# A change to a kernel

A Trainium2 kernel in raw Bass. Each change is traced through the code before it is run; then its result is given, and at the end why.

## The inputs

From the reference program:

~~~python
D_MODEL = 1024
BATCH = 1
SEQ = 512
DEPTH = 1
DEC_BATCH = 8
DEC_SEQ = 1
PAST_LEN = 2048
PAGE_SIZE = 128
HEAD_DIM = 64
N_HEADS = 8
N_KV_HEADS = 2
GROUP = N_HEADS // N_KV_HEADS
ATTN_WIDTH = N_HEADS * HEAD_DIM
KV_WIDTH = N_KV_HEADS * HEAD_DIM
POOL_WIDTH = D_MODEL - ATTN_WIDTH
POOL_WINDOWS = (2, 4, 8, 16)
POOL_GROUP = POOL_WIDTH // len(POOL_WINDOWS)
POOL_BUF = max(POOL_WINDOWS) - 1
IN_WIDTH = ATTN_WIDTH + 2 * KV_WIDTH + POOL_WIDTH
WINDOW = 128
ATTN_BLOCK = 128
N_BUCKETS = 32
MAX_EXACT = 16
REL_MAX_DIST = 128
N_EXPERTS = 32
TOP_K = 4
D_FF = D_MODEL
SWIGLU_LIMIT = 7.0
SWIGLU_ALPHA = 1.702
MOE_BLOCK = 128
EPS = 1e-6
NEG_INF = -1e30
kernel_name = "hybrid_swa_pool_moe_adaln_step"
_drawn_inputs = setup_inputs
def setup_inputs(seed: int = 0) -> dict:
    key = jax.random.key(seed)
    ks = jax.random.split(key, 26)
    def nrm(k, shape, scale):
        return jax.random.normal(k, shape, jnp.float32) * scale
    W_BUF = min(WINDOW, PAST_LEN)
    D = D_MODEL
    return {
        'x_prompt': nrm(ks[0], (BATCH, SEQ, D), 1.0),
        'x_sample': nrm(ks[1], (DEC_BATCH, DEC_SEQ, D), 1.0),
        'cache_k': nrm(ks[2], (DEPTH, DEC_BATCH, W_BUF, N_KV_HEADS, HEAD_DIM), 1.0),
        'cache_v': nrm(ks[3], (DEPTH, DEC_BATCH, W_BUF, N_KV_HEADS, HEAD_DIM), 1.0),
        'state_pool': nrm(ks[4], (DEPTH, DEC_BATCH, POOL_BUF, POOL_WIDTH), 1.0),
        'c_prompt': nrm(ks[5], (BATCH, D), 1.0),
        'c_sample': nrm(ks[6], (DEC_BATCH, D), 1.0),
        'rel_bias': nrm(ks[7], (N_BUCKETS, N_HEADS), 0.5),
        'norm_mix': 1.0 + nrm(ks[8], (DEPTH, D), 0.1),
        'w_ada': nrm(ks[9], (DEPTH, D, 6 * D), D ** -0.5),
        'b_ada': nrm(ks[10], (DEPTH, 6 * D), 0.02),
        'w_in': nrm(ks[11], (DEPTH, D, IN_WIDTH), D ** -0.5),
        'q_norm': 1.0 + nrm(ks[12], (DEPTH, HEAD_DIM), 0.1),
        'k_norm': 1.0 + nrm(ks[13], (DEPTH, HEAD_DIM), 0.1),
        'sinks': nrm(ks[14], (DEPTH, N_HEADS), 1.0),
        'w_pool': nrm(ks[15], (DEPTH, len(POOL_WINDOWS), POOL_GROUP, POOL_GROUP), POOL_GROUP ** -0.5),
        'pool_scale': 0.5 + nrm(ks[16], (DEPTH, POOL_WIDTH), 0.1),
        'w_out': nrm(ks[17], (DEPTH, D, D), D ** -0.5),
        'norm_ffn': 1.0 + nrm(ks[18], (DEPTH, D), 0.1),
        'w_router': nrm(ks[19], (DEPTH, D, N_EXPERTS), D ** -0.5),
        'b_router': nrm(ks[20], (DEPTH, N_EXPERTS), 0.01),
        'w1': nrm(ks[21], (DEPTH, N_EXPERTS, D, 2 * D_FF), D ** -0.5),
        'b1': nrm(ks[22], (DEPTH, N_EXPERTS, 2 * D_FF), 0.01),
        'w2': nrm(ks[23], (DEPTH, N_EXPERTS, D_FF, D), D_FF ** -0.5),
        'b2': nrm(ks[24], (DEPTH, N_EXPERTS, D), 0.01),
    }
def setup_inputs(seed=0):
    import zlib
    import numpy as np
    out = dict(_drawn_inputs(seed))
    spreads = {}
    factors = {'b1': 8.0, 'b2': 8.0}
    for name, (base, spread) in spreads.items():
        noise = np.random.default_rng([zlib.crc32(name.encode()), seed]).standard_normal(out[name].shape)
        drawn = base * np.exp(spread * noise) if base else spread * noise
        out[name] = __import__('jax').numpy.asarray(drawn.astype(out[name].dtype))
    for name, factor in factors.items():
        out[name] = (out[name] * factor).astype(out[name].dtype)
    return out
~~~

## The kernel

This version passes the check below. Parts that the changes do not touch are left out, as marked.

~~~python
from contextlib import ExitStack
import numpy as np
import concourse.bass as bass
from concourse import mybir
from concourse.alu_op_type import AluOpType as ALU
ACT = mybir.ActivationFunctionType
AX_X = mybir.AxisListType.X
F32, F32R, BF16, I32, U32 = (mybir.dt.float32, mybir.dt.float32r, mybir.dt.bfloat16, mybir.dt.int32,
                             mybir.dt.uint32)
P = 128
D = 1024
SEQ, NS = 512, 8
# ... lines 13 to 18 left out
NE, TOPK, DFF = 32, 4, 1024
LIMIT, ALPHA, EPS, NEG = 7.0, 1.702, 1e-6, -1e30
TP = SEQ // P
# ... lines 22 to 30 left out
ORDER = "CCBBCBDDADDBBCCDADCBDDADCBCBCBDD"
PINNED = 2
SPLIT = "AB"
CAP = {"A": 256, "B": 128, "C": 64, "D": 32}
ROWS_PER = {"A": 1, "B": 1, "C": 2, "D": 4}
HALVES = {"A": 4, "B": 2, "C": 1, "D": 1}
# ... lines 37 to 50 left out
BB = counted([2 if c == "A" else 1 for c in ORDER])
GATHERED = [16 * sum(2 if c == "A" else 1 for c in ORDER[p % 2:p + 1:2]) for p in range(NE)]
def pe_order():
    units = []
    for p in range(NE + 1):
        up = [(p, u) for u in range(W1_UNITS)] if p < NE else []
        down = [(p - 1, u) for u in range(W1_UNITS, UNITS)] if p else []
        cut = 4 if p < NE and ORDER[p] == "A" else W1_UNITS
# ... lines 59 to 65 left out
for after, unit in zip(FREED, LOADS[RING:]):
# ... lines 67 to 71 left out
def unit_dmas(p, u):
    return 2 if u < W1_UNITS and ORDER[p] == "A" else 1
# ... lines 74 to 303 left out
def head(nc, m):
# ... lines 305 to 454 left out
    def load_unit(sp, e, p, u):
# ... lines 456 to 463 left out
        elif ORDER[p] == "A":
# ... lines 465 to 474 left out
    with nc.Block() as block:
# ... lines 476 to 712 left out
        def _(act):
# ... lines 714 to 718 left out
            def norm_x(t):
# ... lines 720 to 729 left out
                nc.scalar.activation(m.rstd[0:R, t:t + 1], m.ssq[0:R, t:t + 1], ACT.Sqrt, scale=1.0 / D,
                                     bias=m.eps[0:R, :]).then_inc(s.rms_ready, 1)
                act.wait_ge(s.rstd_ready, t + 1)
                nc.scalar.activation(m.xn[0:R, t % 2, :], m.xs[0:R, t, :], ACT.Copy,
                                     scale=m.rstd[0:R, t:t + 1]).then_inc(s.xn_ready, 1)
# ... lines 735 to 762 left out
            for t in range(TT):
# ... lines 764 to 768 left out
                if t:
                    act.wait_ge(s.hss_ready, t)
                nc.scalar.activation(m.sq[0:R, 0:512], zq[0:R, :], ACT.Square).then_inc(s.sq_ready, 1)
                nc.scalar.activation(m.sq[0:R, 512:640], zk[0:R, 0:KVW], ACT.Square).then_inc(s.sq_ready, 1)
                nc.scalar.copy(m.vt[0:R, t, :], zk[0:R, KVW:2 * KVW]).then_inc(s.vt_ready, 1)
                act.wait_ge(s.hss_ready, t + 1)
                if t:
                    act.wait_ge(s.qk_ready, t)
                nc.scalar.activation(m.hrs[0:R, :], m.hss[0:R, :], ACT.Sqrt, scale=1.0 / HD,
                                     bias=m.eps[0:R, :]).then_inc(s.hrms_ready, 1)
                if t:
                    take_qT(t - 1)
            take_qT(TP)
            for g in range(4):
                act.wait_ge(s.u_ready, g + 1)
                if not g:
                    act.wait_ge(s.pad_ready, 3)
                nc.scalar.copy(m.U[:, g, BUF:], bank[4 + g][:]).then_inc(s.U_ready, 1)
            def exps(t, heads):
                if not heads[0]:
                    act.wait_ge(s.sm_ready, t + 1)
                    if t:
                        act.wait_ge(s.o_ready, t)
                c0 = 0 if t else P
                for h in heads:
                    row = m.Pb[t % 2][:, h, c0:]
                    e = nc.scalar.activation(row, row, ACT.Exp, bias=m.negm[:, h:h + 1], accum_out=m.den[:, h:h + 1])
                    if h % 2:
                        e.then_inc(s.p_ready, 1)
                if heads[-1] == NH - 1:
                    nc.scalar.activation(m.esink[:], m.esink[:], ACT.Exp).then_inc(s.e_ready, 1)
            def take_PT(t, pairs):
                for j in pairs:
                    act.wait_ge(s.pt_tr, 4 * t + j + 1)
                    if 4 * t + j >= 2:
                        act.wait_ge(s.pv_done, 4 * t + j - 1)
                    if t:
                        nc.scalar.copy(m.PT[:, j % 2, :], bank[j % 2][:]).then_inc(s.pt_ev, 1)
                    else:
                        nc.scalar.copy(m.PT[:, j % 2, :].rearrange("p (a b n) -> p a b n", a=2, b=2)[:, :, 1, :],
                                       bank[j % 2][:].rearrange("p (a b n) -> p a b n", a=2, b=2)[:, :, 1, :]
                                       ).then_inc(s.pt_ev, 1)
            def take_attn(t):
                act.wait_ge(s.at_tr, t + 1)
                nc.scalar.copy(m.mixT[:, 0:4, tok(t)],
# ... lines 814 to 822 stand in the diff
                if t < TP - 1:
                    exps(t + 1, range(4 if t else 0, NH))
                act.wait_ge(s.pm_ready, t + 1)
                nc.scalar.activation(m.mixT[:, 4 + t, 0:SEQ], bank[4][:], ACT.Copy,
                                     scale=m.vecsT[:, 8 + t:9 + t]).then_inc(s.pm_done, 1)
            take_attn(TP - 1)
            act.wait_ge(s.pms_ready, 1)
            for g in range(4):
                nc.scalar.activation(m.mixT[:, 4 + g, SEQ:TOK], bank[2][:, g * NS:(g + 1) * NS], ACT.Copy,
                                     scale=m.vecsT[:, 8 + g:9 + g]).then_inc(s.pms_done, 1)
            def squares(t):
                R, n = ROWS[t], TURN.index(t)
                act.wait_ge(s.x1_ready, n + 1)
                if n:
                    act.wait_ge(s.ss2_ready, n)
                nc.scalar.activation(m.junk[0:R, :], m.xs[0:R, t, :], ACT.Square,
                                     accum_out=m.ss2[0:R, t:t + 1]).then_inc(s.ss2_ready, 1)
                act.wait_ge(s.ss2_ready, n + 1)
                nc.scalar.activation(m.rs2[0:R, t:t + 1], m.ss2[0:R, t:t + 1], ACT.Sqrt, scale=1.0 / D,
                                     bias=m.eps[0:R, :]).then_inc(s.rms2_ready, 1)
            def take_h2T(t):
                n = TURN.index(t)
                for half in range(2):
                    act.wait_ge(s.h2_tr, 2 * n + half + 1)
                    if n and not half:
                        act.wait_ge(s.rt_ready, n)
                    nc.scalar.copy(m.h2T[:, 4 * half:4 * half + 4, 0:ROWS[t]],
                                   bank[half][:].rearrange("p (k n) -> p k n", k=4)[:, :, 0:ROWS[t]]
                                   ).then_inc(s.h2T_ready, 1)
            def store_rows(t):
                n = TURN.index(t)
                act.wait_ge(s.h2_ready, n + 1)
                act.dma_start(m.h2d[tok(t), :], m.h2[0:ROWS[t], n % 2, :]).then_inc(h2_free[n % 2], 16)
                act.dma_start(y_rows(o, t), m.xs[0:ROWS[t], t, :]).then_inc(m.x1_last, 16)
            def gate_exps(t):
                R = ROWS[t]
                act.wait_ge(s.gate_in, TURN.index(t) + 1)
                nc.scalar.activation(m.ge[0:R, t, :], m.logits[0:R, t, :], ACT.Exp, bias=m.gmax[0:R, t:t + 1])
                nc.scalar.activation(m.v8[0:R, t, 0:TOPK], m.v8[0:R, t, 0:TOPK], ACT.Exp, bias=m.gmax[0:R, t:t + 1],
                                     accum_out=m.gsum[0:R, t:t + 1]).then_inc(s.gate_exp, 1)
            warmed = [0]
            def table(function):
                if warmed[0]:
                    act.wait_ge(s.warm, warmed[0])
                warmed[0] += 1
# ... lines 868 to 1173 left out
        def _(pe):
# ... lines 1175 to 1249 left out
                    mm(bank[6][0:64, 0:P + 1], m.rel64[:].rearrange("p b h -> p (b h)"), m.oh_s[:], start=True,
                       stop=True).then_inc(s.bias64_tr, 1)
                    pe.wait_ge(s.bias64_ready, 1)
                if t == TP:
                    pe.wait_ge(s.h_ready, KC + 1)
                if t == TP:
                    pe.wait_ge(s.mr_ready, 4)
                    for k in range(KC):
                        for g in range(4):
                            last = mm(bank[3][32 * g:32 * g + R, 0:320], m.hT[:, k, tok(t)],
                                      m.w_in[:, k, 320 * g:320 * g + 320], start=(k == 0), stop=(k == KC - 1))
                    last.then_inc(s.z_ready, 1)
                    turn_qk(t - 1)
                    continue
                if t >= 2:
                    pe.wait_ge(s.qk_ready, t - 1)
                    pe.wait_ge(s.vt_ready, t - 1)
                for k in range(KC):
                    if not t:
                        if not k % 2:
                            bias_line(k)
                            bias_line(k + 1)
                        pe.wait_ge(win_in[k // 2], 16)
                        pe.wait_ge(s.h_ready, k + 1)
                    mm(bank[b][0:R, :], m.hT[:, k, tok(t)], m.w_in[:, k, 0:512], start=(k == 0), stop=(k == KC - 1))
                    last = mm(bank[b + 1][0:R, 0:256], m.hT[:, k, tok(t)], m.w_in[:, k, 512:768], start=(k == 0),
                              stop=(k == KC - 1))
                last.then_inc(s.z_ready, 1)
                if t:
                    turn_qk(t - 1)
            for g in range(4):
                if not g % 2:
                    pe.wait_ge(s.vt_ready, 3 + g // 2)
                    pe.wait_ge(s.qk_ready, 3 + g // 2)
                for k in range(KC):
                    last = mm(bank[4 + g][:], m.w_in[:, k, 768 + g * P:768 + (g + 1) * P], m.hT[:, k, 0:SEQ],
                              start=(k == 0), stop=(k == KC - 1))
                last.then_inc(s.u_ready, 1)
            turn_qk(TP)
            pe.wait_ge(s.us_rows, 2)
            for g in range(4):
                last = tr(bank[3][:, g * NS:(g + 1) * NS], m.uslast[:, g * P:(g + 1) * P], m.ident[0:NS, 0:NS])
            last.then_inc(s.us_tr, 1)
            pe.wait_ge(s.qT_ready, TT)
            pe.wait_ge(s.small_in, 12 * 16)
# ... lines 1295 to 1305 stand in the diff
                        pe.wait_ge(s.U_ready, j + 1)
                    if not j and t >= 2:
                        pe.wait_ge(s.pm_done, t - 1)
                    if j == 3 and t >= 2:
                        pe.wait_ge(s.mr_ready, 2 * t + 2)
                    g, odd = j // 2, j % 2
                    half = slice(64 * odd, 64 * odd + 64)
                    for a in range(2):
                        last = mm(bank[4 + j][:, a * 256 + c0:a * 256 + 256], m.qT[half, 2 * g + a, tok(t)],
                                  m.kT[half, g, t * P - P + c0:t * P + P], start=True, stop=True)
                    last.then_inc(s.sc_ready, 1)
            def turn_P(t, j):
                pe.wait_ge(s.p_ready, 4 * t + j + 1)
                if 4 * t + j >= 2:
                    pe.wait_ge(s.pt_ev, 4 * t + j - 1)
                else:
                    pe.wait_ge(s.spT_ready, 1)
                    pe.wait_ge(s.kT_ready, TT)
                for a in range(2):
                    for kb in range(0 if t else 1, 2):
                        last = tr(bank[j % 2][:, (2 * a + kb) * P:(2 * a + kb + 1) * P],
                                  m.Pb[t % 2][:, 2 * j + a, kb * P:(kb + 1) * P], m.ident[:])
                last.then_inc(s.pt_tr, 1)
            def values(t, j):
                pe.wait_ge(s.pt_ev, 4 * t + j + 1)
                if not j:
                    if t:
                        pe.wait_ge(s.at_ev, t)
                    else:
                        pe.wait_ge(s.Us_ready, 1)
                for a in range(2):
                    h = 2 * j + a
                    g = h // GROUP
                    for kb in range(0 if t else 1, 2):
                        last = mm(bank[3][:, h * HD:(h + 1) * HD], m.PT[:, j % 2, (2 * a + kb) * P:(2 * a + kb + 1) * P],
                                  m.vt[:, t - 1 + kb, g * HD:(g + 1) * HD], start=(kb == (0 if t else 1)),
                                  stop=(kb == 1))
                last.then_inc(s.pv_done, 1)
            def turn_attn(t):
                pe.wait_ge(s.attn_ready, t + 1)
                for c in range(4):
                    last = tr(bank[3][:, c * P:(c + 1) * P], m.attn[:, c * P:(c + 1) * P], m.ident[:])
                last.then_inc(s.at_tr, 1)
# ... lines 1349 to 1362 stand in the diff
                turn_P(t, 2)
                values(t, 1)
                turn_P(t, 3)
                ada(4 * t + 10)
                pe.wait_ge(s.pooled, t + 1)
                pe.wait_ge(s.sc_used, 4 * min(t + 2, TP))
                if t:
                    pe.wait_ge(s.pm_done, t)
                mm(bank[4][:], m.w_pool[:, t, :], m.dT[:], start=True, stop=True).then_inc(s.pm_ready, 1)
                values(t, 2)
                ada(4 * t + 11)
                values(t, 3)
            turn_attn(TP - 1)
            pe.wait_ge(s.newkv_in, 32)
            pe.wait_ge(s.sc_used, 4 * TP)
            pe.wait_ge(s.pt_ev, 4 * TP)
            for half in range(2):
                for b in range(4):
                    last = tr(bank[(6, 1)[half]][:, b * P:(b + 1) * P], m.Kc[:, 4 * half + b, :], m.ident[:])
                last.then_inc(s.kc_tr, 1)
            for g in range(4):
                last = tr(bank[0][0:BUF, g * P:(g + 1) * P], m.U[:, g, SEQ:SEQ + BUF], m.ident[:])
            last.then_inc(s.ur_tr, 1)
            pe.wait_ge(s.wout_in, 64)
            pe.wait_ge(s.pm_done, 4)
            pe.wait_ge(s.at_ev, TP)
            def sample_scores():
                pe.wait_ge(s.dTs_ready, 4)
                pe.wait_ge(s.mr_ready, CHUNKS)
                for g in range(4):
                    last = mm(bank[2][:, g * NS:(g + 1) * NS], m.w_pool[:, g, :], m.dTs[:, g, :], start=True, stop=True)
                last.then_inc(s.pms_ready, 1)
                pe.wait_ge(s.kcT_ready, 2)
                pe.wait_ge(s.qs_ready, NH)
                pe.wait_ge(s.ur_ready, 1)
                for b in range(NS):
                    for g in range(NKV):
                        c = (b * NKV + g) * GROUP
                        last = mm(bank[1 - g][:, c:c + GROUP], m.KcT[64 * g:64 * g + 64, b, :], m.qsT[64 * g:64 * g + 64, g, b, :],
                                  start=True, stop=True)
                last.then_inc(s.s_sc, 1)
            def sample_values():
                pe.wait_ge(s.s_pts, 1)
                for b in range(NS):
                    for g in range(NKV):
# ... lines 1408 to 1498 left out
def experts(nc, m):
# ... lines 1500 to 1511 left out
    bias_used, out_ev, scat_done = sem("b12_used"), sem("out_ev"), sem("scat_done")
# ... lines 1513 to 1516 left out
    sample_step, sample_ready, scat_sample, scaled = (sem(n) for n in ("sample_step", "sample_ready", "scat_sample",
# ... lines 1518 to 1528 left out
    def blocks(c):
        return 2 if c == "A" else 1
# ... lines 1531 to 1538 left out
    def gate_up(c, h):
        if c == "A":
# ... lines 1541 to 1547 left out
    def out_banks(c, b):
        if c == "A" and b:
# ... lines 1550 to 1562 left out
    def act_place(c, h):
        if c == "A":
# ... lines 1565 to 1569 left out
    with nc.Block() as block:
        @block.sync
        def _(sp):
# ... lines 1573 to 1600 left out
            sp.wait_ge(unit_used, extra * UNITS + ALL_USED)
            sp.wait_ge(scat_sample, extra * 16 + 16 * BB[NE])
            sp.dma_start(m.yfs[:], by_64(m.sums)).then_inc(sums_in, 16)
            sp.wait_ge(f_ready, 1)
            sp.wait_ge(scat_done, extra * 16 + 16 * BB[NE])
            sp.dma_start(by_64(y_rows(o, TP)), m.yfs[:]).then_inc(f_out, 16)
            sp.wait_ge(f_out, 16)
        @block.gpsimd
        def _(gp):
            limit = {n: gp.to_reg(TOK * n - 1) for n in (1, 2, 4)}
            y_limit = {n: gp.to_reg(SEQ * n - 1) for n in (1, 2, 4)}
            sums_limit = {n: gp.to_reg(NS * n - 1) for n in (1, 2, 4)}
            def load_bias(e, buf):
                gp.dma_start(m.bt[buf], m.bd[ds(e), :, :].rearrange("e r c -> (e r) c")).then_inc(bias_in[buf], 16)
            def bias(p):
                if p < NE:
                    if p >= BIAS_BUFS:
                        gp.wait_ge(bias_used, p - BIAS_BUFS + 1)
                    load_bias(experts_of[p], p % BIAS_BUFS)
            def copy_columns(e, buf):
                gp.tensor_copy(m.pcol[:, buf, :], m.posm[:, ds(e), :].rearrange("p e t -> p (e t)")).then_inc(pc_ready, 1)
                gp.tensor_copy(m.pb[:, buf].rearrange("p t w -> p (t w)"),
                               m.found[:, ds(e), :, :].rearrange("p e t w -> p (e t w)")).then_inc(pc_ready, 1)
            def pick(p, e):
                if p >= 4:
                    gp.wait_ge(i_done, p - 2)
                copy_columns(e, p % 4)
            def pick_static(p):
                if p < NE:
                    experts_of[p] = gp.value_load(m.eid[0:1, p:p + 1], min_val=0, max_val=NE - 1)
                    pick(p, experts_of[p])
            def gather(p):
                if p >= NE:
                    return
                n = ROWS_PER[ORDER[p]]
                gp.wait_ge(idx_ready, p + 1)
                if p >= 2:
                    gp.wait_ge(tx_tr, HB[p - 1])
                for b in range(blocks(ORDER[p])):
                    gp.indirect_dma_start(m.xg[p % 2][:, b, 0:D // n], None, h2d_of[n],
                                          bass.IndirectOffsetOnAxis(ap=m.slot_tok[:, p % 6, b:b + 1], axis=0),
                                          bounds_check=limit[n], oob_is_err=False).then_inc(xg_in[p % 2], 16)
            def scatter_samples(p):
                n = ROWS_PER[ORDER[p]]
                gp.wait_ge(sample_ready, p + 1)
# ... lines 1646 to 1653 stand in the diff
                                          compute_op=ALU.add).then_inc(scat_sample, 16)
            def scatter(p):
                n = ROWS_PER[ORDER[p]]
# ... lines 1657 to 1664 stand in the diff
                    gp.indirect_dma_start(y_of[n],
                                          bass.IndirectOffsetOnAxis(ap=m.slot_tok[:, p % 6, b:b + 1], axis=0),
                                          scaled_rows(p, b), None, bounds_check=y_limit[n], oob_is_err=False,
                                          compute_op=ALU.add).then_inc(scat_done, 16)
            experts_of = [0] * NE
            bias(0)
            gp.wait_ge(xg_init, 1)
            gather(0)
            gp.wait_ge(gates_ready, 1)
            experts_of[1] = 1
            pick(1, 1)
            gp.wait_ge(xg_init, 2)
            gather(1)
            bias(1)
            gp.wait_ge(eid_ready, 1)
            for p in range(2, 4):
                pick_static(p)
            gp.wait_ge(xg_init, 3)
# ... lines 1683 to 1692 stand in the diff
                e = gp.value_load(m.eid[0:1, ds(x + NE)], min_val=0, max_val=NE - 1)
                gp.wait_ge(bias_used, x + NE)
                gp.sem_inc(gathers, 1)
                load_bias(e, 0)
                gp.wait_ge(i_done, x + (NE + 1))
                gp.tensor_copy(m.bcol[:], m.base[:, ds(x)]).then_inc(pc_ready, 1)
                copy_columns(e, 0)
                gp.wait_ge(idx_ready, x + (NE + 1))
                gp.wait_ge(tx_tr, x * 2 + HB[NE])
                gp.sem_inc(gathers, 1)
                gp.indirect_dma_start(m.xg[0][:, 0, :], None, m.h2d,
                                      bass.IndirectOffsetOnAxis(ap=m.slot_tok[:, 0, 0:1], axis=0),
                                      bounds_check=limit[1], oob_is_err=False).then_inc(xg_in[0], 16)
                gp.wait_ge(out_ev, x + (BB[NE] + 1))
                gp.wait_ge(scat_sample, x * 16 + 16 * BB[NE])
                gp.sem_inc(stores, 1)
                gp.indirect_dma_start(m.sums, bass.IndirectOffsetOnAxis(ap=m.slot_sample[:, 0, 0:1], axis=0),
                                      m.ost[:], None, bounds_check=sums_limit[1], oob_is_err=False,
                                      compute_op=ALU.add).then_inc(scat_sample, 16)
                gp.wait_ge(scaled, x + (BB[NE] + 1))
                gp.wait_ge(scat_done, x * 16 + 16 * BB[NE])
                gp.sem_inc(stores, 1)
                gp.indirect_dma_start(y, bass.IndirectOffsetOnAxis(ap=m.slot_tok[:, 0, 0:1], axis=0),
                                      m.ost[:], None, bounds_check=y_limit[1], oob_is_err=False,
                                      compute_op=ALU.add).then_inc(scat_done, 16)
                gp.wait_ge(scat_done, x * 16 + 16 * (BB[NE] + 1))
            gp.wait_ge(extra_ready, 1)
            extras(gp, one)
        @block.scalar
        def _(act):
            def take_x(c, g, buf, before, split):
                k, n = x_place(c, g)
                to = (m.xTh if split else m.xT)[buf]
                act.wait_ge(tx_tr, before + g + 1)
                nc.scalar.copy(to[:, k:k + n, :].rearrange("p k n -> p (k n)"), bank[6][:, 0:n * P]).then_inc(x_ev, 1)
            def take_act(c, h, before, split):
                k, n = act_place(c, h)
                to = m.aTh if split else m.aT
                act.wait_ge(ta_tr, before + h + 1)
                nc.scalar.activation(to[:, k:k + n, :].rearrange("p k n -> p (k n)"), bank[7][:, 0:n * P],
                                     ACT.Copy, scale=1.0 / ALPHA).then_inc(a_ev, 1)
            def swish(c, h, before):
                gate = gate_up(c, h)[2]
                act.wait_ge(gmin_ready, before + h + 1)
                nc.scalar.activation(gate, gate, ACT.Silu, scale=ALPHA).then_inc(silu_ready, 1)
            def gated(p):
# ... lines 1739 to 1742 left out
                for b in range(blocks(c)):
                    k = BB[p] + b
                    if k and not b and p < NE - 1:
                        act.wait_ge(scat_done, 16 * k)
                    outs = out_banks(c, b)
                    for n, src in enumerate(outs):
                        w = src.shape[-1]
                        done = nc.scalar.activation(out_rows(p, b)[:, n * w:(n + 1) * w], src, ACT.Copy,
                                                    scale=m.slot_gate[:, p % 6, b:b + 1])
                    done.then_inc(out_ev, 1)
# ... lines 1753 to 1769 left out
            def last_act(p, n):
                if p >= 0:
                    c = ORDER[p]
                    h = (2 if c == "A" else 0) + n
# ... lines 1774 to 1778 left out
            for p in range(NE):
                c = ORDER[p]
                if c == "A":
# ... lines 1782 to 1815 left out
            def one(x):
# ... lines 1817 to 1823 left out
                act.wait_ge(scat_done, x * 16 + 16 * BB[NE])
                for n, src in enumerate(out_banks("B", 0)):
                    done = nc.scalar.activation(m.ost[:, n * 512:(n + 1) * 512], src, ACT.Copy,
                                                scale=m.slot_gate[:, 0, 0:1])
                done.then_inc(out_ev, 1)
# ... lines 1829 to 1831 left out
        def _(v):
# ... lines 1833 to 1838 left out
                return m.rows[:, at:at + n]
            def one_hot(p):
                if p >= NE:
                    return
                c = ORDER[p]
                parts = ROWS_PER[c]
                n = CAP[c]
                if p:
                    v.wait_ge(pc_ready, 2 * p)
                    v.wait_ge(i_done, p + 1)
                at, slot = m.pcol[:, p % 4, :] if p else m.posm[:, 0, :], row(C_SLOT, n)
                if parts == 1:
                    v.tensor_tensor(m.oh[:, :, 0:n], at.unsqueeze(2).to_broadcast([P, TT, n]),
                                    slot.unsqueeze(1).to_broadcast([P, TT, n]), ALU.is_equal).then_inc(oh_ready, 1)
                else:
                    shape = [P, TT, parts, n]
                    v.tensor_tensor(m.oh[:, :, 0:P].rearrange("p t (q n) -> p t q n", q=parts),
                                    at.unsqueeze(2).unsqueeze(3).to_broadcast(shape),
                                    slot.unsqueeze(1).unsqueeze(2).to_broadcast(shape),
                                    ALU.is_equal).then_inc(oh_ready, 1)
            def indices(p):
                if p >= NE:
                    return
                c = ORDER[p]
                n, b = ROWS_PER[c], blocks(c)
                v.wait_ge(i_done, p + 2 if p else 1)
                if p >= 6:
                    v.wait_ge(scat_done, 16 * BB[p - 5])
                slots(n, b, p % 6, p + 1)
            def slots(n, b, buf, count):
                found = bank[6][:, 0:5 * b].rearrange("p (b w) -> p b w", w=5)
                v.tensor_reduce(m.slot_raw[:, 0:b], found[:, :, 0:2], AX_X, ALU.add).then_inc(idx_step, 1)
                if count > 1:
                    v.tensor_reduce(m.slot_gate[:, buf, 0:b], found[:, :, 2:5], AX_X, ALU.add)
                v.wait_ge(idx_step, count)
                v.tensor_scalar(m.slot_tok[:, buf, 0:b], m.slot_raw[:, 0:b], float(n),
                                m.offs[:, n // 2:n // 2 + 1], ALU.mult, ALU.add).then_inc(idx_ready, 1)
                v.tensor_scalar(m.sample_row[:, 0:b], m.slot_raw[:, 0:b], float(n),
                                m.offs[:, 3 + n // 2:4 + n // 2], ALU.mult, ALU.add).then_inc(sample_step, 1)
                v.wait_ge(sample_step, count)
                v.scalar_tensor_tensor(m.slot_sample[:, buf, 0:b], m.sample_row[:, 0:b], -64.0, m.sample_row[:, 0:b],
                                       ALU.mult, ALU.max).then_inc(sample_ready, 1)
            def scale(p):
                if p < 0:
                    return
# ... lines 1884 to 1894 stand in the diff
                                               m.gf[part, w * q:w * q + w], ALU.mult)
                    last.then_inc(scaled, 1)
            def limit(c, h, before, first):
                g, u, gate, up = gate_up(c, h)
                v.wait_ge(act_ready, before + first)
                v.tensor_scalar(gate, g, LIMIT, None, ALU.min).then_inc(gmin_ready, 1)
                v.wait_ge(ta_tr, before + first)
                v.tensor_scalar(up, u, LIMIT, -LIMIT, ALU.min, ALU.max).then_inc(gu_free, 1)
            def glu(c, h, before):
                _, _, gate, up = gate_up(c, h)
                v.wait_ge(gu_free, before + h + 1)
                v.wait_ge(silu_ready, before + h + 1)
                v.scalar_tensor_tensor(up, up, 1.0, gate, ALU.add, ALU.mult).then_inc(act_ready, 1)
            def swiglu(p, first, place):
                c = ORDER[p]
                v.wait_ge(unit_used, place)
                if p >= 2 and ORDER[p - 2] == "A" and c in "AB":
                    v.wait_ge(scat_done, 16 * BB[p - 1])
                if c in SPLIT:
                    limit(c, first, HB[p], first)
                    low_to(place + 2)
                    limit(c, first + 1, HB[p], first)
                    glu(c, first, HB[p])
                    glu(c, first + 1, HB[p])
                else:
                    limit(c, 0, HB[p], 0)
                    low_to(place + 2)
                    glu(c, 0, HB[p])
            low_count = [0]
            def low_to(place):
                while low_count[0] < len(SPLIT_UNITS) and USED[SPLIT_UNITS[low_count[0]]] <= place:
                    n = low_count[0]
                    slot = SLOT[SPLIT_UNITS[n]]
                    for h in range(2):
                        half = slice(h * D, (h + 1) * D)
                        v.wait_ge(hi_done, 2 * n + h + 1)
                        v.tensor_tensor(m.rawr[slot][:, half], m.raw[:, slot, half],
                                        m.hi[:, (2 * n + h) % HI, :].bitcast(F32), ALU.subtract).then_inc(lo_done, 1)
                    low_count[0] += 1
            def low_x(p, g):
                if p < NE and ORDER[p] in SPLIT and g < HALVES[ORDER[p]]:
                    k, n = x_place(ORDER[p], g)
                    v.wait_ge(x_ev, HB[p] + g + 1)
                    v.tensor_tensor(m.xTl[p % 2][:, k:k + n, :].rearrange("p k n -> p (k n)"), bank[6][:, 0:n * P],
                                    m.xTh[p % 2][:, k:k + n, :].bitcast(F32).rearrange("p k n -> p (k n)"),
# ... lines 1940 to 1947 left out
            def last_act(p, n):
                low_act(p, (2 if ORDER[p] == "A" else 0) + n)
# ... lines 1950 to 1989 left out
                step(v.tensor_tensor(ge, ge, m.mask[:, 3:5, :], ALU.mult))
                step(v.tensor_tensor(ge, ge, m.gsum[:, 3:5].unsqueeze(2).to_broadcast(both), ALU.mult))
                step(v.tensor_copy(g1, ge))
                step(v.tensor_tensor(ge, ge, g1, ALU.subtract))
                step(v.tensor_copy(g2, ge))
                step(v.tensor_tensor(ge, ge, g2, ALU.subtract))
                v.tensor_copy(g3, ge).then_inc(gates_ready, 1)
            one_hot(0)
            v.memset(m.xg[0][:, 0, 0:512], 0.0).then_inc(xg_init, 1)
            indices(0)
            gates()
            v.memset(m.xg[1][:, 0, 0:512], 0.0).then_inc(xg_init, 1)
            v.wait_ge(i_done, 2)
            v.tensor_reduce(m.slot_gate[:, 0, 0:1], bank[6][:, 8:11].unsqueeze(1), AX_X, ALU.add).then_inc(gates_ready, 1)
            one_hot(1)
            indices(1)
            ranks()
            v.memset(m.xg[1][:, 0, 512:D], 0.0)
            v.memset(m.xg[0][:, 0, 512:D], 0.0)
            v.memset(m.xg[0][:, 1, :], 0.0).then_inc(xg_init, 1)
            one_hot(2)
            for p in range(NE):
                c = ORDER[p]
                if c == "A":
                    low_to(USED[p, 0] + 2)
                    last_act(p - 1, 0)
                    low_to(USED[p, 1] + 2)
                    last_act(p - 1, 1)
                    low_to(USED[p, 2] + 1)
                    indices(p + 2)
                    low_to(USED[p, 3])
                    one_hot(p + 3)
                    low_to(USED[p, 3] + 1)
                    scale(p - 2)
                    swiglu(p, 0, USED[p, 3])
                    low_to(USED[p, 4] + 2)
                    low_act(p, 0)
                    low_to(USED[p, 5] + 2)
                    low_act(p, 1)
                    low_to(USED[p, 7] + 1)
                    swiglu(p, 2, USED[p, 7])
                    continue
                low_to(USED[p, 1] + 2)
                last_act(p - 1, 0)
                low_to(USED[p, 2] + 1)
# ... lines 2035 to 2044 stand in the diff
                swiglu(p, 0, USED[p, 7])
                if p == ORDER.index("A") - 2:
                    extra_passes()
            low_to(ALL_USED)
            last_act(NE - 1, 0)
            last_act(NE - 1, 1)
            scale(NE - 2)
            scale(NE - 1)
            def one(x):
                v.wait_ge(pc_ready, x * 3 + (2 * NE + 1))
                v.scalar_tensor_tensor(m.oh[:, :, 0:P], m.pcol[:, 0, :].unsqueeze(2).to_broadcast([P, TT, P]), m.bcol[:, 0:1],
                                       row(C_SLOT, P).unsqueeze(1).to_broadcast([P, TT, P]), ALU.subtract,
                                       ALU.is_equal).then_inc(oh_ready, 1)
                v.wait_ge(i_done, x + (NE + 2))
                v.wait_ge(scat_done, x * 16 + 16 * BB[NE])
                slots(1, 1, 0, x + (NE + 1))
                v.wait_ge(unit_used, x * UNITS + (ALL_USED + W1_UNITS))
                for h in range(2):
                    limit("B", h, x * 2 + HB[NE], 0)
                for h in range(2):
                    glu("B", h, x * 2 + HB[NE])
                v.wait_ge(scat_sample, x * 16 + 16 * (BB[NE] + 1))
                v.tensor_tensor(m.ost[:], m.ost[:], m.gf[:], ALU.mult).then_inc(scaled, 1)
            v.wait_ge(extra_ready, 1)
            extras(v, one)
            v.wait_ge(last_in, 2 * 16)
            v.wait_ge(sums_in, 16)
            v.tensor_tensor(m.yfs[:], m.yfs[:], m.gfs[:], ALU.mult).then_inc(f_scaled, 1)
            v.wait_ge(f_scaled, 1)
            v.tensor_tensor(m.yfs[:], m.yfs[:], m.xfs[:], ALU.add).then_inc(f_ready, 1)
        @block.tensor
        def _(pe):
            tr = nc.tensor.transpose
            def mm(out, lhsT, rhs, start=False, stop=False):
                return nc.tensor.matmul(out, lhsT, rhs, start=start, stop=stop, skip_group_check=True)
            def find(c, table, w=5):
                for b in range(blocks(c)):
                    for t in range(TT):
                        last = mm(bank[6][:, 5 * b:5 * b + w], m.oh[:, t, b * P:(b + 1) * P], table[:, t, 0:w],
                                  start=not t, stop=t == TP)
                last.then_inc(i_done, 1)
            def find_slots(p):
                if p < NE:
                    pe.wait_ge(oh_ready, p + 1)
                    if p > 1:
# ... lines 2090 to 2119 left out
            def up_bias(c, j, bias):
                if c == "A":
# ... lines 2122 to 2182 left out
            def three(banks, high, low, hi, lo, stop):
                for n in range(2):
                    mm(banks[n], high, hi[:, 512 * n:512 * n + 512])
                for n in range(2):
                    mm(banks[n], high, lo[:, 512 * n:512 * n + 512])
                for n in range(2):
                    last = mm(banks[n], low, hi[:, 512 * n:512 * n + 512], stop=stop)
                return last
            def split_unit(p, u):
                c, n, slot = ORDER[p], NTH[p, u], SLOT[p, u]
                for h in range(2):
# ... lines 2194 to 2200 left out
                    elif c == "A":
# ... lines 2202 to 2219 left out
            def down(p):
# ... lines 2221 to 2223 left out
                if p:
                    pe.wait_ge(out_ev, BB[p])
# ... lines 2226 to 2233 left out
            def turn_last_act(p, n):
                if p >= 0:
                    c = ORDER[p]
                    h = (2 if c == "A" else 0) + n
# ... lines 2238 to 2252 left out
            for p in range(NE):
# ... lines 2254 to 2257 left out
                if p >= 2 and ORDER[p - 2] == "A" and c in "AB":
                    pe.wait_ge(out_ev, BB[p - 1])
# ... lines 2260 to 2263 left out
                if c == "A":
# ... lines 2265 to 2297 left out
            def one(x):
# ... lines 2299 to 2309 left out
                pe.wait_ge(out_ev, x + BB[NE])
# ... lines 2311 to 2381 left out
~~~

## The check

Each version is built for the chip and then run in the instruction-level simulator with its race detector on. The run must end, and the outputs must be finite and agree with the reference within bounds. A version can fail by a data race, a semaphore race, a deadlock, NaN or inf, wrong values, a read of memory that it has not written, or a refusal by the build. The simulator fills memory that was never written with NaN and refuses most reads of bytes that still belong to an earlier tile.

## Change 1, to the kernel above

~~~diff
--- before.py
+++ after.py
@@ -814,9 +814,10 @@
                                bank[3][:].rearrange("p (k n) -> p k n", k=4)).then_inc(s.at_ev, 1)
             exps(0, range(NH))
             for t in range(TP):
+                take_PT(t, (0, 1))
                 if t:
                     take_attn(t - 1)
-                take_PT(t, (0, 1, 2))
+                take_PT(t, (2,))
                 if 0 < t < TP - 1:
                     exps(t + 1, range(0, 4))
                 take_PT(t, (3,))
@@ -1295,11 +1296,11 @@
             for g in range(4):
                 last = tr(bank[0][:, g * 120:(g + 1) * 120], m.sp[:, g * P:(g + 1) * P], m.ident[0:120, 0:120])
             last.then_inc(s.sp_tr, 1)
-            def score(t):
+            def score(t, banks=range(4)):
                 c0 = 0 if t else P
                 pe.wait_ge(s.qT_ready, t + 1)
                 pe.wait_ge(s.kT_ready, t + 1)
-                for j in range(4):
+                for j in banks:
                     if t:
                         pe.wait_ge(s.sc_used, 4 * (t - 1) + j + 1)
                     else:
@@ -1349,14 +1350,16 @@
             score(0)
             for t in range(TP):
                 if t + 1 < TP:
-                    score(t + 1)
+                    score(t + 1, range(3 if t else 4))
                 ada(4 * t + 8)
                 if not t:
                     ada(4 * t + 9)
                 turn_P(t, 0)
+                if 0 < t < TP - 1:
+                    score(t + 1, (3,))
+                turn_P(t, 1)
                 if t:
                     turn_attn(t - 1)
-                turn_P(t, 1)
                 if t:
                     ada(4 * t + 9)
                 values(t, 0)
@@ -1646,8 +1649,8 @@
                 for b in range(blocks(ORDER[p])):
                     k = BB[p] + b
                     gp.wait_ge(out_ev, k + 1)
-                    if k:
-                        gp.wait_ge(scat_sample, 16 * k)
+                    if p:
+                        gp.wait_ge(scat_sample, 16 * BB[p])
                     gp.indirect_dma_start(sums_of[n],
                                           bass.IndirectOffsetOnAxis(ap=m.slot_sample[:, p % 6, b:b + 1], axis=0),
                                           out_rows(p, b), None, bounds_check=sums_limit[n], oob_is_err=False,
@@ -1657,8 +1660,8 @@
                 for b in range(blocks(ORDER[p])):
                     k = BB[p] + b
                     gp.wait_ge(scaled, k + 1)
-                    if k:
-                        gp.wait_ge(scat_done, 16 * k)
+                    if p:
+                        gp.wait_ge(scat_done, 16 * BB[p])
                     else:
                         gp.wait_ge(m.x1_out, 3 * 16)
                         gp.wait_ge(m.x1_last, 2 * 16)
@@ -1683,10 +1686,13 @@
             for p in range(NE + 2):
                 if p:
                     bias(p + 1)
-                if p >= 2:
+                rows_first = 2 <= p < NE and ORDER[p] == "A"
+                if rows_first:
                     scatter_samples(p - 2)
                 pick_static(p + 4)
                 gather(p + 2)
+                if p >= 2 and not rows_first:
+                    scatter_samples(p - 2)
                 if p >= 2:
                     scatter(p - 2)
             def one(x):
@@ -1884,11 +1890,11 @@
                 n, w = ROWS_PER[ORDER[p]], D // ROWS_PER[ORDER[p]]
                 if not p:
                     v.wait_ge(gf_in, 16)
+                if p < NE - 1:
+                    v.wait_ge(scat_sample, 16 * BB[p + 1])
+                else:
+                    v.wait_ge(out_ev, BB[NE])
                 for b in range(blocks(ORDER[p])):
-                    if p < NE - 1:
-                        v.wait_ge(scat_sample, 16 * (BB[p] + b + 1))
-                    else:
-                        v.wait_ge(out_ev, BB[p] + b + 1)
                     for q in range(n):
                         part = slice(P // n * q, P // n * q + P // n)
                         last = v.tensor_tensor(scaled_rows(p, b)[part], out_rows(p, b)[part],
@@ -2035,10 +2041,11 @@
                 indices(p + 2)
                 low_to(USED[p, 3] + 1)
                 last_act(p - 1, 1)
-                scale(p - 2)
                 low_to(USED[p, 4] + 1)
                 for g in range(4):
                     low_to(USED[p, 4 + g] + 1)
+                    if g == 1:
+                        scale(p - 2)
                     low_x(p + 1, g)
                     if not g:
                         one_hot(p + 3)
~~~

### Trace

**Step 1. Hunks.**
1. ACT: `take_PT(t, (0, 1))` moves ahead of `take_attn(t - 1)`. It touches banks 0, 1, 3, m.PT, m.mixT, pt_ev and at_ev.
2. PE: `score` takes a bank list.
3. PE: bank 7 of score(t+1) moves behind `turn_P(t, 0)` for t = 1, 2, and `turn_P(t, 1)` moves ahead of `turn_attn(t - 1)`.
4. GpSimd: the scatter_samples and scatter waits become per pass (scat_sample, scat_done, m.sums, y).
5. GpSimd loop: scatter_samples goes behind pick and gather, except in A passes.
6. DVE: `scale` waits once per pass.
7. DVE: `scale(p - 2)` moves into the g loop at g == 1.

**Step 2. Are all scores still issued, once and in order?** t=0 gives score(1, range(4)). t=1 gives banks 4-6 of score(2), then (3,). t=2 does the same for score(3). t=3 gives nothing, since `t + 1 < TP` and `0 < t < TP - 1` are both false. score(0) uses the default. sc_ready still counts j = 0..3 in order, so 4t+j+1 keeps its meaning.

**Step 3. Can the late bank 7 write overlap a reader or an ada chunk?** For t=1, score(2,(3,)) waits `sc_used` 4·1+3+1 = 8, so tile 1's scores have left bank 7. It also waits `mr_ready` 2·2+2 = 6. For t=2 the values are 12 and 8.

ada(12) now sits in front of it. The loop's last call is ada(23), and a wait on CHUNKS follows. If two calls make a chunk, ada(10), ada(11) form chunk 5, and `mr_ready` 6 covers it. ada(12) and ada(13) would then be chunk 6, opened before the bank 7 write and closed after it. Is chunk 6 in bank 7? The ada body is left out. The special wait at j == 3 covers exactly the finished odd chunk. In the old order ada(12) followed straight after a bank 7 score, so an even chunk there would have had to wait for tile 2's softmax. The printed lines point to another bank, but they do not settle it.

**Step 4. Can PE and ACT lock?** Take t=1.
- PE: turn_P(1,0) needs p_ready 5 (exps(1), issued in ACT trip 0) and pt_ev 3 (take_PT(0,2)). Score bank 7 needs earlier work only. turn_P(1,1) needs pt_ev 4, which is take_PT(0,3). Then turn_attn(0) needs attn_ready 1.
- ACT: take_PT(1,0) needs pt_tr 5 and pv_done 3. take_PT(1,1) needs pt_tr 6 and pv_done 4, and values(0,3) was issued in PE trip 0. Then take_attn(0) needs at_tr 1, from the PE instruction directly after turn_P(1,1).
- values(1,0) waits pt_ev 5 and at_ev 1, both served.
- exps(2, 0..3) waits sm_ready 3, which needs the full score(2). PE issues that before turn_attn(0), as before.

At t=3, turn_P(3,1) wants pt_ev 12 = take_PT(2,3), which precedes it. No cycle appears on the printed side.

**Step 5. Overwrites in banks 0, 1 and 3.** turn_P(t,1) rewrites bank 1 after pt_ev 4t, the copy of (t-1,3). m.PT half 1 is rewritten after pv_done 4t, the last reader's count. turn_attn writes bank 3 after attn_ready t, and values(t,0) writes it after at_ev t. Each access keeps its own wait, so the swap removes no ordering.

**Step 6. Two accumulating scatters in flight.** ORDER has A at 8, 16 and 22; only there does blocks() give 2. For p=8, BB[8]=8: both blocks wait 128, so the second DMA is issued without a wait for the first one's completion. The Trainium skill's DMA page warns that an accumulating DMA beside another access of the same bytes can lose a write. Do the blocks share rows? Both belong to one expert; the one-hot matches each token's position against the slot numbers, so a token takes one slot and lands in one block. With A, n=1, so row equals token. Empty slots are skipped through `bounds_check=..., oob_is_err=False`, provided m.offs sends them out of range; its values are left out. The real bytes are disjoint. Whether the race detector goes by the actual rows or by the whole destination cannot be read from the code.

The next pass waits 16·BB[9] = 160, so different experts, which may repeat a token, remain serialized.

**Step 7. Could a partial count fool a wait?** The DMA page warns that a wait can pass early when two DMAs in flight share a semaphore. With two in flight after 128, any wait for 144 would be unsound. Printed waits: the scatters' own use BB[p]; scale now uses 16·BB[p+1] = 160 for p=8; ACT's `gated` waits only for `not b`, at BB[p]; indices uses BB[p-5], swiglu BB[p-1], and the extras and SP BB[NE] or BB[NE] + 1, plus the extra passes. All are pass boundaries. The old 16·(BB[p]+b+1) in `scale` was the value that would have broken, and hunk 6 replaces it.

**Step 8. First and last scatter.** `else` after `if p:` now means p=0. ORDER[0] is C, one block, so the m.x1_out waits still run before the first write of y. `scale(NE-1)` waits out_ev BB[NE]; it does not depend on scat_sample.

**Step 9. GpSimd reorder.** At p=9 (D): pick_static(13), gather(11), scatter_samples(7), scatter(7). gather(11) needs idx_ready 12 from indices(11) in DVE pass 9, and tx_tr HB[10], the transposes of pass 9's rows. indices(11) precedes scale(7) in that pass, so scale's wait on scat_sample 16·BB[8] can be met. indices(11) itself waits scat_done 16·BB[6], issued in trip 7. pick_static(13) waits i_done 11, find(9). No circle closes.

In A passes scatter_samples stays first; their scale placement is unchanged. At p=32 and 33 pick and gather return, and `2 <= p < NE` guards ORDER.

**Step 10. Late scale.** In pass p it follows low_to(USED[p,5]+1), low_x(p+1,0) and one_hot(p+3). low_x needs gather(p+1), issued in GpSimd trip p-1, now ahead of the sample scatter. one_hot needs pick(p+3), also from trip p-1. ACT's gated(p-1) waits scatter(p-2), hence this scale; for a non-A pass `cut` = W1_UNITS suggests the down units of p-1 come after all up units of p. Scale at unit 5 should then lie before gated(p-1). The ACT loop is left out, so its hi copies cannot be placed exactly. swiglu's scat_done wait comes later in the same DVE stream and is served.

**Step 11. Forecast.** No fault is established. The riskiest new access is the pair of unserialized accumulating scatters of an A pass; distinct slots per token and the pass-boundary waits, notably `v.wait_ge(scat_sample, 16 * BB[p + 1])`, close it. The residual risks are a detector that counts whole destinations, and the unseen bank of ada. A pass is expected.

Verdict before the run: it passes the check (chance of passing: 74 in 100).

### Result

The version passed the check.

## Why change 1 passed

A near version failed with a semaphore race:

~~~text
SemaphoreRace: DVE (I-8449) waits for semaphore $153 scat_sample >= 144, which can be met by Pool (I-5753) (incremented it to 144) and also by Pool (I-5756) (incremented it to 160): on hardware the wait may pass after either.
~~~

From that version to this one:

~~~diff
--- before.py
+++ after.py
@@ -1891,9 +1891,9 @@
                 if not p:
                     v.wait_ge(gf_in, 16)
+                if p < NE - 1:
+                    v.wait_ge(scat_sample, 16 * BB[p + 1])
+                else:
+                    v.wait_ge(out_ev, BB[NE])
                 for b in range(blocks(ORDER[p])):
-                    if p < NE - 1:
-                        v.wait_ge(scat_sample, 16 * (BB[p] + b + 1))
-                    else:
-                        v.wait_ge(out_ev, BB[p] + b + 1)
                     for q in range(n):
                         part = slice(P // n * q, P // n * q + P // n)
~~~

The place most easily broken is an A pass, where `blocks` gives 2. At p = 8, BB[8] = 8 and BB[9] = 10. Both blocks now wait only for `16 * BB[p]` = 128, so both scatters into m.sums can be in flight, each adding 16 to scat_sample. The value 144 can then come from either one.

The near version kept `16 * (BB[p] + b + 1)` in `scale`. For b = 0 that is 144, the value in the message, which names two Pool increments that can meet it. The pair is named; that it belongs to pass 8 follows from the count.

The version that passed waits once, `v.wait_ge(scat_sample, 16 * BB[p + 1])` = 160, before either block is scaled, and 160 needs both full increments. In the kernel before the change the per-block wait was safe because Pool waited `16 * k` before each scatter, so block 1 started only at 144.

The rule is in the message, and the Trainium skill's DMA page agrees: two DMAs in flight on one semaphore make a partial count meaningless. The printed scat_done waits in `gated`, `indices` and `swiglu` also stop at pass boundaries. Within a pass, one slot per token keeps the two blocks' rows apart.

The trace in hindsight. Step 7 decided it: it listed waits on both counters, found them on pass boundaries, and named the old value in `scale` as the one that would have broken, as the near version shows.

Step 10 has one false phrase: gather(p+1) is "now ahead of the sample scatter". That fails where p-1 is an A pass (8, 16, 22), because `if rows_first:` puts scatter_samples first there.

Step 6's "row equals token" does not hold for m.sums: `sums_limit` bounds its rows at NS - 1 = 7 for n = 1, and slot_sample adds another column of m.offs. Distinct tokens still get distinct rows, so the step's conclusion stands.

Step 6 left m.offs unseen, step 3 the bank of ada, and step 10 the ACT loop. The result settles, for the simulator only, that its detector accepts the two unserialized scatters and that no deadlock arises. Behaviour on a chip was not run.

To carry over. When DMAs that share one completion semaphore stop waiting for each other, list every wait on that semaphore and check that none uses a count between the first and the last of the group, unless the increments it does not count are ordered after that wait or after the increments it counts.
